# A change to a kernel

A Trainium2 kernel in Tile. Each change is traced through the code before it is run; then its result is given, and at the end why.

## The inputs

From the reference program:

~~~python
D_MODEL = 1024
BATCH = 1
SEQ = 512
DEPTH = 2
N_MIXERS = 2
N_CONV_LAYERS = (DEPTH + 1) // 2
N_MLA_LAYERS = DEPTH // 2
N_DENSE_LAYERS = (DEPTH + 1) // 2
N_MOE_LAYERS = DEPTH // 2
CONV_WIDTH = 3
N_HEADS = 8
QK_NOPE_DIM = 128
QK_ROPE_DIM = 64
QK_HEAD_DIM = QK_NOPE_DIM + QK_ROPE_DIM
V_HEAD_DIM = 128
Q_LORA_RANK = 384
KV_LORA_RANK = 256
ROPE_THETA = 10000.0
Q_BLOCK = 128
D_FF_DENSE = 2816
N_EXPERTS = 8
TOP_K = 2
D_FF_EXPERT = 2048
EPS = 1e-6
kernel_name = "hybrid_shortconv_mla_moe_trunk"
_drawn_inputs = setup_inputs
def setup_inputs(seed: int = 0) -> dict:
    key = jax.random.key(seed)
    ks = jax.random.split(key, 24)
    f32 = jnp.float32
    res_scale = (2 * DEPTH) ** -0.5
    def w(k, shape, fan_in, extra=1.0):
        return jax.random.normal(k, shape, f32) * (fan_in ** -0.5) * extra
    def gain(k, shape):
        return 1.0 + 0.02 * jax.random.normal(k, shape, f32)
    x = jax.random.normal(ks[0], (BATCH, SEQ, D_MODEL), f32)
    start = jax.random.randint(ks[1], (BATCH, 1), 0, 4096, dtype=jnp.int32)
    positions = (start + jnp.arange(SEQ, dtype=jnp.int32)[None, :]).astype(jnp.int32)
    return {
        "x": x,
        "positions": positions,
        "norm_mix": gain(ks[2], (DEPTH, D_MODEL)),
        "norm_ffn": gain(ks[3], (DEPTH, D_MODEL)),
        "conv_w_in": w(ks[4], (N_CONV_LAYERS, D_MODEL, 3 * D_MODEL), D_MODEL),
        "conv_w": w(ks[5], (N_CONV_LAYERS, CONV_WIDTH, D_MODEL), CONV_WIDTH),
        "conv_w_out": w(ks[6], (N_CONV_LAYERS, D_MODEL, D_MODEL), D_MODEL, res_scale),
        "mla_w_down": w(ks[7], (N_MLA_LAYERS, D_MODEL, Q_LORA_RANK + KV_LORA_RANK + QK_ROPE_DIM), D_MODEL),
        "mla_q_a_norm": gain(ks[8], (N_MLA_LAYERS, Q_LORA_RANK)),
        "mla_kv_a_norm": gain(ks[9], (N_MLA_LAYERS, KV_LORA_RANK)),
        "mla_w_uq": w(ks[10], (N_MLA_LAYERS, Q_LORA_RANK, N_HEADS * QK_HEAD_DIM), Q_LORA_RANK),
        "mla_w_ukv": w(ks[11], (N_MLA_LAYERS, KV_LORA_RANK, N_HEADS * (QK_NOPE_DIM + V_HEAD_DIM)), KV_LORA_RANK),
        "mla_q_norm": gain(ks[12], (N_MLA_LAYERS, QK_HEAD_DIM)),
        "mla_k_norm": gain(ks[13], (N_MLA_LAYERS, QK_HEAD_DIM)),
        "mla_w_o": w(ks[14], (N_MLA_LAYERS, N_HEADS * V_HEAD_DIM, D_MODEL), N_HEADS * V_HEAD_DIM, res_scale),
        "ffn_w_gate": w(ks[15], (N_DENSE_LAYERS, D_MODEL, D_FF_DENSE), D_MODEL),
        "ffn_w_up": w(ks[16], (N_DENSE_LAYERS, D_MODEL, D_FF_DENSE), D_MODEL),
        "ffn_w_down": w(ks[17], (N_DENSE_LAYERS, D_FF_DENSE, D_MODEL), D_FF_DENSE, res_scale),
        "moe_router": w(ks[18], (N_MOE_LAYERS, D_MODEL, N_EXPERTS), D_MODEL),
        "moe_w_gate": w(ks[19], (N_MOE_LAYERS, N_EXPERTS, D_MODEL, D_FF_EXPERT), D_MODEL),
        "moe_w_up": w(ks[20], (N_MOE_LAYERS, N_EXPERTS, D_MODEL, D_FF_EXPERT), D_MODEL),
        "moe_w_down": w(ks[21], (N_MOE_LAYERS, N_EXPERTS, D_FF_EXPERT, D_MODEL), D_FF_EXPERT, res_scale),
    }
def setup_inputs(seed=0):
    import zlib
    import numpy as np
    out = dict(_drawn_inputs(seed))
    spreads = {}
    factors = {'norm_ffn': 2.747,
     'mla_q_a_norm': 8.0,
     'mla_kv_a_norm': 7.525,
     'mla_q_norm': 8.0,
     'mla_k_norm': 8.0}
    for name, (base, spread) in spreads.items():
        noise = np.random.default_rng([zlib.crc32(name.encode()), seed]).standard_normal(out[name].shape)
        drawn = base * np.exp(spread * noise) if base else spread * noise
        out[name] = __import__('jax').numpy.asarray(drawn.astype(out[name].dtype))
    for name, factor in factors.items():
        out[name] = (out[name] * factor).astype(out[name].dtype)
    return out
~~~

## The kernel

This version passes the check below. Parts that the changes do not touch are left out, as marked.

~~~python
import math
from contextlib import ExitStack
from functools import partial
from itertools import chain
import concourse.bass as bass
import concourse.tile as tile
from concourse import mybir
from concourse.bass import ds
from concourse._compat import with_exitstack
F32 = mybir.dt.float32
F32R = mybir.dt.float32r
BF16 = mybir.dt.bfloat16
# ... lines 13 to 18 left out
P = 128
T = 512
D = 1024
NB = D // P
# ... lines 23 to 25 left out
NE = 8
# ... lines 27 to 45 left out
class Stream:
# ... lines 47 to 55 left out
    def load(self, parts=None):
        src, w, _, wt = self.chunks[self.n_raw]
        pool, n = self.ring.pop(0)
        self.ring.append((pool, n))
        t = pool.tile([P, wt], F32, name="w_raw", tag="w_raw", bufs=n)
# ... lines 61 to 70 left out
    def split_hi(self):
        k = self.n_split
        _, w, lo_dt, wt = self.chunks[k]
# ... lines 74 to 77 left out
    def split_lo(self):
        k = self.n_lo
        _, w, lo_dt, wt = self.chunks[k]
# ... lines 81 to 84 left out
    def split(self, parts=None, lag=False):
# ... lines 86 to 91 left out
        _, w, lo_dt, wt = self.chunks[k]
# ... lines 93 to 118 left out
    def block(self):
        if self.j == TW:
            self.chunk()
            self.j = 0
        s = slice(self.j * P, (self.j + 1) * P)
        self.j += 1
        return self.hi[self.k][:, s], self.lo[self.k][:, s]
class Blocks:
    def __init__(self, tiles):
        self.tiles = tiles
# ... lines 129 to 131 left out
def hybrid_trunk_kernel(ctx, tc, xT_in, pos_in, vecs_in, rope_g, invf_in, ident_in, cst_in, info_in, dslot_in,
                        tab_init, w_a, w_hp, w_o, router_in, w_moe, out):
    nc = tc.nc
    mm = nc.tensor.matmul
# ... lines 136 to 154 left out
    xT = right(xtctx, "xtpool").tile([P, NB, T], F32, name="xT")
    xpool = right(xctx, "xpool")
    ws = Stream(nc, right(wctx, "rpool"), right(wctx, "wpool"), chunks, 1, 2)
    ws.limit = n_dense
    ws.raw_limit = n_dense
# ... lines 160 to 162 left out
    for kb in range(NB):
# ... lines 164 to 183 left out
    rhl = cpool.tile([P, NB, 2 * NE], F32R, name="rhl")
    def constants(pool):
# ... lines 186 to 190 left out
        rt = pool.tile([P, NB, NE], F32, name="rt", bufs=1)
# ... lines 192 to 200 left out
        tt(rt, rt, vec[:, V_FFN1:V_FFN1 + NB][:, :, None].to_broadcast([P, NB, NE]), ALU.mult)
# ... lines 202 to 218 left out
    def rows3(pss, n, xh, xl, xb=None):
        at = [(ps, kc) for ps in pss for kc in range(n)]
        while at:
            m = min(len(at), TW - ws.j % TW)
            part, at = at[:m], at[m:]
            w = [ws.block() for _ in part]
            if xb is None:
                for (ps, kc), (wh, wl) in zip(part, w):
                    mm(ps, wh, xh[:, kc, :], start=kc == 0, stop=False)
                    mm(ps, wh, xl[:, kc, :], start=False, stop=False)
                    mm(ps, wl, xh[:, kc, :], start=False, stop=kc == n - 1)
                continue
            for (ps, kc), (wh, _) in zip(part, w):
                mm(ps, wh, xh[:, kc, :], start=kc == 0, stop=False)
                mm(ps, wh, xl[:, kc, :], start=False, stop=False)
            for (ps, kc), (_, wl) in zip(part, w):
                mm(ps, wl, xb[:, kc, :], start=False, stop=kc == n - 1)
# ... lines 236 to 255 left out
    def split_x(xs, kb, g, pool, xb=None):
        xh, xl, acc = xs
# ... lines 258 to 262 left out
    def tok_sums(ps, acc):
        for tb in range(TB):
            mm(ps[:, tb:tb + 1], acc[:, tb * P:(tb + 1) * P], ones[:, 0:1], start=True, stop=True)
    rctx = ExitStack()
    rope_pool = rctx.enter_context(tc.tile_pool(name="rope", bufs=1))
    with tc.tile_pool(name="dn", bufs=1) as dn, tc.tile_pool(name="dt", bufs=2) as dt, \
            tc.tile_pool(name="dps", bufs=8, space=PSUM) as dps:
        def psum():
            return dps.tile([P, T], F32, name="ps", tag="ps")
        def norm_bcast(acc):
            ps = psum()
            mm(ps, ones, acc, start=True, stop=True)
# ... lines 275 to 283 left out
        ps = psum()
        for i in range(10):
            mm(ps, warm[:, 0:P], warm, start=i == 0, stop=i == 9)
        xs = new_xs()
        xb = dn.tile([P, NB, T], BF16, name="xb")
        rows0 = [psum() for _ in range(3)]
        first = chain(ws.split(parts[0]), ws.split(parts[1]))
        ws.manual = True
        for kb in range(NB):
# ... lines 293 to 295 left out
            split_x(xs, kb, V_MIX0, dt, xb)
            w = [ws.block() for _ in rows0]
            for ps, (wh, _) in zip(rows0, w):
                mm(ps, wh, xs[0][:, kb, :], start=kb == 0, stop=False)
                mm(ps, wh, xs[1][:, kb, :], start=False, stop=False)
            for ps, (_, wl) in zip(rows0, w):
                mm(ps, wl, xb[:, kb, :], start=False, stop=kb == NB - 1)
        list(first)
        ws.manual = False
# ... lines 305 to 311 left out
        for i in range(NB):
            pc, pu, pb = rows0 if i == 0 else [psum() for _ in range(3)]
            if i:
                rows3([pc, pu, pb], NB, xs[0], xs[1], xb)
            if i == 0:
                r = norm_bcast(xs[2])
# ... lines 318 to 336 left out
        xs = new_xs()
        xb = dn.tile([P, NB, T], BF16, name="xb")
        for fos in PAIRS:
            rows = [psum() for _ in fos]
            rows3(rows, NB, gh, gl, gb)
            for fo, ps in zip(fos, rows):
                tt(xT[:, fo, :], ps, xT[:, fo, :], ALU.add)
                split_x(xs, fo, V_FFN0, dt, xb)
        for half in range(2):
# ... lines 346 to 348 left out
            for f in range(11):
                pg, pu = psum(), psum()
                rows3([pg, pu], NB, xs[0], xs[1], xb)
                if half == 0 and f == 0:
                    r = norm_bcast(xs[2])
                g = dt.tile([P, T], F32, name="t1")
                tt(g, pg, r, ALU.mult)
                act(g, g, AF.Silu)
                u = dt.tile([P, T], F32, name="t2")
                tt(u, pu, r, ALU.mult)
                tt(u, u, g, ALU.mult)
                nc.scalar.copy(ah[:, f, :], u)
                tt(al[:, f, :], u, ah[:, f, :].bitcast(F32), ALU.subtract)
                nc.scalar.copy(ab[:, f, :], u)
            if half == 1:
                xs = new_xs()
            for fos in PAIRS:
                rows = [psum() for _ in fos]
                rows3(rows, 11, ah, al, ab)
                for fo, ps in zip(fos, rows):
                    tt(xT[:, fo, :], ps, xT[:, fo, :], ALU.add)
                    if half == 1:
                        split_x(xs, fo, V_MIX1, dt)
    man = ExitStack()
    man.enter_context(tc.manual_schedule())
    ws.manual = True
    list(ws.load())
    mctx = ExitStack()
    mp = mctx.enter_context(tc.tile_pool(name="mp", bufs=1))
    mps = mctx.enter_context(tc.tile_pool(name="mps", bufs=8, space=PSUM))
    mt = mctx.enter_context(tc.tile_pool(name="mt", bufs=2))
    m1ctx = ExitStack()
    m1 = m1ctx.enter_context(tc.tile_pool(name="m1", bufs=1))
    def psum():
        return mps.tile([P, T], F32, name="ps", tag="ps")
    def small(shape, name, bufs=2):
        return spool.tile([P] + shape, F32, name=name, tag=f"s_{name}", bufs=bufs)
    def bc(ap, shape):
        return ap[:, :, None].to_broadcast(shape)
    def split_ps(hi, lo, ps, g=None):
        if g is None:
            return [lambda: nc.scalar.copy(hi, ps), lambda: tt(lo, ps, hi.bitcast(F32), ALU.subtract)]
        return [lambda: act(hi, ps, AF.Copy, scale=g),
                lambda: stt(lo, ps, g, hi.bitcast(F32), op0=ALU.mult, op1=ALU.subtract)]
    def split_next(n=4):
        k = ws.n_split
        w = ws.chunks[k][1]
        ws.hi[k], ws.lo[k] = [ws.pool.tile([P, CW], dt, name=t, tag=t, bufs=2)
                              for t, dt in (("w_hi", F32R), ("w_lo", ws.chunks[k][2]))]
        ws.n_split += 1
        ws.n_lo += 1
        def step(i):
            c = slice(i * w // n, (i + 1) * w // n)
            hi, raw = ws.hi[k][:, c], ws.raw[k][:, c]
            nc.scalar.copy(hi, raw)
            def low():
                tt(ws.lo[k][:, c], raw, hi.bitcast(F32), ALU.subtract)
                if i == n - 1:
                    del ws.raw[k]
                    if ws.n_raw < ws.raw_limit:
                        list(ws.load())
            return [low]
        return [partial(step, i) for i in range(n)]
    slot, due = [0], []
    def emit(*items):
        now = []
        for f in items:
            for n, stage in enumerate(f() or ()):
                now.append((slot[0] + 1 + n, stage))
        ready = [x for x in due if x[0] <= slot[0]]
        due[:] = [x for x in due if x[0] > slot[0]] + now
        for _, stage in sorted(ready, key=lambda x: x[0]):
            stage()
        slot[0] += 1
    ch = mp.tile([P, 5, T], F32R, name="ch")
    cl = mp.tile([P, 5, T], F32R, name="cl")
    acc_q = m1.tile([P, T], F32, name="acc_q")
    m = cpool.tile([P, 12], F32, name="m12")
    rs = cpool.tile([P, 12], F32, name="rs12")
    r1sq = cpool.tile([P, 4], F32, name="r1sq")
    ssr = cpool.tile([P, 4], F32, name="ssr")
    sc2 = cpool.tile([P, 8], F32, name="sc2")
    r1, s_cq, s_ckv = rs[:, 0:4], rs[:, 4:8], rs[:, 8:12]
    def down_mm():
# ... lines 433 to 440 stand in the diff
        def high():
            act(ch[:, i, :], ps, AF.Copy, scale=col(g))
            act(sq, ps, AF.Square)
        def low():
            stt(cl[:, i, :], ps, col(g), ch[:, i, :].bitcast(F32), op0=ALU.mult, op1=ALU.subtract)
            if sq is not acc:
                tt(acc, acc, sq, ALU.add)
        return [high, low]
    def token_scale(c, acc, n):
        ps = psum()
        tok_sums(ps[:, 0:4], acc)
        mc = m[:, c:c + 4]
        if c:
            tt(mc, ps[:, 0:4], r1sq, ALU.mult)
            ts(mc, mc, 1.0 / n, EPS, op0=ALU.mult, op1=ALU.add)
        else:
            ts(mc, ps[:, 0:4], 1.0 / n, EPS, op0=ALU.mult, op1=ALU.add)
        rsqrt_s(rs[:, c:c + 4], mc)
        if c:
            tt(rs[:, c:c + 4], rs[:, c:c + 4], r1, ALU.mult)
        else:
            tt(r1sq, r1, r1, ALU.mult)
    def rope(dst, src, nh, which, t0=0, nt=TB, tt=tt):
        t = [tables[:, which, i, t0:t0 + nt, None, :].to_broadcast([P, nt, nh, 32]) for i in range(4)]
        a = mt.tile([P, 4, 32], F32, name="ra", bufs=1).rearrange("p (t h) d -> p t h d", h=nh)
        b = mt.tile([P, 4, 32], F32, name="rb2", bufs=1).rearrange("p (t h) d -> p t h d", h=nh)
        x1, x2 = src[:, :, :, 0:32], src[:, :, :, 32:64]
        tt(a, x1, t[0], ALU.mult)
        tt(b, x2, t[1], ALU.mult)
        tt(dst[:, :, :, 0:32], a, b, ALU.subtract)
        tt(a, x2, t[2], ALU.mult)
        tt(b, x1, t[3], ALU.mult)
        tt(dst[:, :, :, 32:64], a, b, ALU.add)
    b8 = [P, TB, 2]
    class Pair:
        def __init__(s, hp):
            s.hp = hp
            s.n_h, s.n_o = (0, 1, 2, 4)[hp], (3, 5, 6, 7)[hp]
            s.qT, s.kT, s.qr, s.kr, s.p = {}, {}, {}, {}, {}
        def begin(s):
            s.q_sb = mp.tile([P, TB, 2, 192], F32, name="q_sb")
            s.k_sb = mp.tile([P, TB, 2, P], F32, name="k_sb")
            s.v = [mt.tile([P, TB, 2, P], F32R, name=n) for n in ("vh", "vl")]
            s.ssq, s.ssk = small([TB, 2], "ssq"), small([TB, 2], "ssk")
        def arenas(s):
            s.o = [t[:, 2 * (s.hp % 2):2 * (s.hp % 2) + 2, :] for t in o_ar]
            s.qr = [t[:, 0, :] for t in qk_ar]
            s.kr = [[t[:, 1, :], t[:, 2, :]] for t in qk_ar]
            s.qTl = [t[:, 3, :] for t in qk_ar]
        def kv(s, tb):
            wh, wl = ws.hi[NA + s.n_h], ws.lo[NA + s.n_h]
            t_s = slice(tb * P, (tb + 1) * P)
            ps = psum()
            for kc in range(2):
                w_s = slice(1152 + kc * 512, 1152 + (kc + 1) * 512)
                mm(ps, ch[:, 3 + kc, t_s], wh[:, w_s], start=kc == 0, stop=False)
                mm(ps, ch[:, 3 + kc, t_s], wl[:, w_s], start=False, stop=False)
                mm(ps, cl[:, 3 + kc, t_s], wh[:, w_s], start=False, stop=kc == 1)
            pv = ps.rearrange("p (h k d) -> p h k d", h=2, k=2)
            hi, lo = split_ps(s.v[0][:, tb], s.v[1][:, tb], pv[:, :, 1, :], s_ckv[:, tb:tb + 1])
            def high():
                nc.scalar.copy(s.k_sb[:, tb], pv[:, :, 0, :])
                for h in range(2):
                    junk = mt.tile([P, 192], F32, name="junk", bufs=1)
                    act(junk[:, 0:P], pv[:, h, 0, :], AF.Square, accum_out=s.ssk[:, tb, h:h + 1])
                hi()
            return [high, lo]
        def q(s, tb):
            wh, wl = ws.hi[NA + s.n_h], ws.lo[NA + s.n_h]
            t_s = slice(tb * P, (tb + 1) * P)
            ps = psum()[:, 0:384]
            for kc in range(3):
                w_s = slice(kc * 384, (kc + 1) * 384)
                mm(ps, ch[:, kc, t_s], wh[:, w_s], start=kc == 0, stop=False)
                mm(ps, ch[:, kc, t_s], wl[:, w_s], start=False, stop=False)
                mm(ps, cl[:, kc, t_s], wh[:, w_s], start=False, stop=kc == 2)
            def copy():
                nc.scalar.copy(s.q_sb[:, tb], ps.rearrange("p (h d) -> p h d", h=2))
                for h in range(2):
# ... lines 520 to 522 left out
        def k_scales(s):
# ... lines 524 to 536 left out
        def k_scaled(s):
            for h in range(2):
                tt(s.k_sb[:, :, h, :], s.k_sb[:, :, h, :], s.a_k[:, :, h:h + 1].to_broadcast([P, TB, P]), ALU.mult)
        def q_rope(s, i):
# ... lines 541 to 544 left out
        def q_scales(s):
# ... lines 546 to 552 left out
        def transposed(s, dst, src, g=None):
            ps = psum()
            for tb in range(TB):
                nc.tensor.transpose(ps[:, tb * P:(tb + 1) * P], src(tb), ident)
            return split_ps(dst[0], dst[1], ps, g)
        def tr_kr(s, h):
            return s.transposed(s.kr[h], lambda tb: s.krh[:, tb, h].rearrange("p u d -> p (u d)"))
        def tr_qr(s):
            ps = psum()
            for tb in range(TB):
                nc.tensor.transpose(ps[:, tb * P:(tb + 1) * P], s.qro[:, tb], ident)
            own = [slice(64 * h, 64 * h + 64) for h in range(2)]
            def high():
                for h in range(2):
                    nc.scalar.copy(s.qr[h][own[h], :], ps[own[h], :])
            def low():
                for h in range(2):
                    tt(s.qr[h][own[1 - h], :], ps[own[h], :], s.qr[h][own[h], :].bitcast(F32), ALU.subtract)
            return [high, low]
        def tr_k(s, h):
            s.kT[h] = [mt.tile([P, T], F32R, name=n) for n in ("kTh", "kTl")]
            return s.transposed(s.kT[h], lambda tb: s.k_sb[:, tb, h, :], col(V_KN))
        def tr_q(s, h):
            s.qT[h] = [mt.tile([P, T], F32R, name="qTh"), s.qTl[h]]
            return s.transposed(s.qT[h], lambda tb: s.q_sb[:, tb, h, 0:P], col(V_QN))
        def scores(s, h, qb):
            n = (qb + 1) * P
            q_s = slice(qb * P, n)
            ps = psum()
            i = 0
            for a, b in ((0, 0), (0, 1), (1, 0)):
                mm(ps[:, 0:n], s.qT[h][a][:, q_s], s.kT[h][b][:, 0:n], start=i == 0, stop=False)
                i += 1
            for k in s.kr[h]:
                mm(ps[:, 0:n], s.qr[h][:, q_s], k[:, 0:n], start=False, stop=False)
            mm(ps[:, q_s], ident_b, mask_b, start=False, stop=True)
            sc = ps[:, 0:n]
            mx, rsum = small([1], "mx", 4), small([1], "rsum", 4)
            sq_ap = s.s_q[:, qb, h:h + 1]
            p = s.p[h, qb] = mt.tile([P, T], F32, name="p", bufs=4)[:, 0:n]
            def high():
                nc.vector.tensor_reduce(mx, sc, axis=AX.X, op=ALU.max)
                ts(mx, mx, sq_ap, -1.0, op0=ALU.mult, op1=ALU.mult)
            def exp():
                act(p, sc, AF.Exp, bias=mx, scale=sq_ap, accum_out=rsum)
            def scale():
                nc.vector.reciprocal(rsum, rsum)
                ts(p, p, rsum, None, op0=ALU.mult)
            return [high, exp, scale]
        def probs(s, h, qb):
            p = s.p.pop((h, qb))
            if qb == 0:
                s.pt = [mp.tile([P, TB, T], F32R, name=n) for n in ("pth", "ptl")]
            n = (qb + 1) * P
            q_s = slice(qb * P, n)
            pt = psum()
            for kb in range(qb + 1):
                nc.tensor.transpose(pt[:, kb * P:(kb + 1) * P], p[:, kb * P:(kb + 1) * P], ident)
            hi, lo = [t[:, 0:qb + 1, q_s] for t in s.pt]
            return split_ps(hi, lo, pt[:, 0:n].rearrange("p (k q) -> p k q", q=P))
        def values(s, h):
            ps = psum()
            vh, vl = s.v
            for kb in range(TB):
                k_s = slice(kb * P, T)
                mm(ps[:, k_s], vh[:, kb, h, :], s.pt[0][:, kb, k_s], start=kb == 0, stop=False)
                mm(ps[:, k_s], vh[:, kb, h, :], s.pt[1][:, kb, k_s], start=False, stop=False)
                mm(ps[:, k_s], vl[:, kb, h, :], s.pt[0][:, kb, k_s], start=False, stop=kb == TB - 1)
            return split_ps(s.o[0][:, h, :], s.o[1][:, h, :], ps)
        def out_mm(s, ps, fo):
            wh, wl = ws.hi[NA + s.n_o], ws.lo[NA + s.n_o]
            for h in range(2):
                b_s = slice((2 * fo + h) * P, (2 * fo + h + 1) * P)
                mm(ps, wh[:, b_s], s.o[0][:, h, :], start=h == 0, stop=False)
                mm(ps, wh[:, b_s], s.o[1][:, h, :], start=False, stop=False)
                mm(ps, wl[:, b_s], s.o[0][:, h, :], start=False, stop=h == 1)
        def out_row(s, fo):
            ps = psum()
            s.out_mm(ps, fo)
            return [lambda: tt(xT[:, fo, :], ps, xT[:, fo, :], ALU.add)]
    pairs = [Pair(hp) for hp in range(4)]
    p0, p1 = pairs[0:2]
# ... lines 635 to 642 stand in the diff
        for tb in range(TB):
            nc.tensor.transpose(pst[:, tb * 64:(tb + 1) * 64], kr_raw[0:64, tb * P:(tb + 1) * P], ident[0:64, 0:64])
        def copy():
            nc.vector.tensor_copy(kr_t, pst[:, 0:256].rearrange("p (t d) -> p t d", t=TB))
        def rest():
            rope(kr, kr_t[:, :, None, :], 1, 1)
            for tb in range(TB):
                junk = mt.tile([P, 192], F32, name="junk", bufs=1)
                act(junk[:, 0:64], kr_t[:, tb, :], AF.Square, accum_out=ssr[:, tb:tb + 1])
            tt(ssr, ssr, r1sq, ALU.mult)
        return [copy, rest]
    def kv_scale():
        token_scale(8, acc_kv, 256)
        tt(sc2[:, 4:8], s_ckv, s_ckv, ALU.mult)
    def q_scale():
        token_scale(4, acc_q, 384)
        tt(sc2[:, 0:4], s_cq, s_cq, ALU.mult)
    kr_raw = mt.tile([P, T], F32, name="kr_raw", tag="p", bufs=4)
    kr_t = m1.tile([P, TB, 64], F32, name="kr_t")
# ... lines 662 to 702 stand in the diff
                  W=(4, 6, 7, 8, 17, 21, 22, 24))] * 2,
           dict(n=16, S=(0, 1, 2, 3, 8, 9, 10, 11), T=(4, 5, 6, 7, 12, 13, 14, 15), V=11, W=(3, 5, 7, 9))]
    def later(f, *args):
        return lambda: [partial(f, *args)]
    def plan(hp):
        cur, nxt, prv, y = pairs[hp], pairs[hp + 1] if hp < 3 else None, pairs[hp - 1] if hp else None, lay[hp]
        f = [[] for _ in range(y["n"])]
        def put(i, *fs):
            f[i].extend(fs)
        if prv:
            put(2, partial(prv.values, 1))
            put(0 if nxt else 3, *tr(cur, "k1", "q1"))
            put(1 if nxt else 4, *tr(cur, "kr1"))
        put(y["V"], partial(cur.values, 0))
        for i, (n_s, n_t) in enumerate(zip(y["S"], y["T"])):
            put(n_t, partial(cur.probs, *divmod(i, TB)))
# ... lines 719 to 726 stand in the diff
            put(7, *tr(nxt, "k0"))
            put(8, later(nxt.q_rope, 1), *tr(nxt, "kr0"))
            put(9, later(nxt.q_scales))
            put(11, *tr(nxt, "q0"))
            put(12, *tr(nxt, "qr"))
        elif nxt:
            put(1, nxt.begin, kv[hp + 1][0])
            put(3, kv[hp + 1][1])
            put(4, kv[hp + 1][2])
            put(5, kv[hp + 1][3])
            put(6, later(nxt.k_scales))
            put(7, q[hp + 1][0])
            put(8, q[hp + 1][1])
            put(10, q[hp + 1][2])
            put(10, later(nxt.k_scaled))
            put(11, q[hp + 1][3])
            put(9, later(nxt.q_rope, 0))
            put(12, later(nxt.q_rope, 1))
            put(13, *tr(nxt, "k0"))
            put(14, *tr(nxt, "kr0"))
            put(17, *tr(nxt, "q0"))
            put(21, later(nxt.q_scales))
            put(23, *tr(nxt, "qr"))
            for i, fo in zip((12, 15, 18, 19, 21, 22, 25, 26), o):
                put(i, fo)
        else:
            for i, fo in zip((5, 6, 7, 9, 13, 14), o):
                put(i, fo)
        return f
    todo = []
    for hp in range(4):
        for i, fs in enumerate(plan(hp)):
            if i in lay[hp]["W"]:
                todo = todo or split_next()
                fs = fs + [todo.pop(0)]
            emit(*fs)
    emit(partial(pairs[2].out_row, 6))
    emit(partial(pairs[2].out_row, 7))
    emit()
    emit(partial(pairs[3].values, 1))
    while due:
        emit()
    acc = xpool.tile([P, T], F32, name="acc")
    mctx.close()
    rctx.close()
    mraw = ctx.enter_context(tc.tile_pool(name="mraw", bufs=1, reuse_waits="tile"))
    wmoe = ctx.enter_context(tc.tile_pool(name="wmoe", bufs=1, reuse_waits="tile"))
    fp = ctx.enter_context(tc.tile_pool(name="fp", bufs=2, reuse_waits="tile"))
    octx, pctx = ExitStack(), ExitStack()
    ot = octx.enter_context(tc.tile_pool(name="ot", bufs=2, reuse_waits="tile"))
    lps = pctx.enter_context(tc.tile_pool(name="lps", bufs=1, space=PSUM, reuse_waits="tile"))
    ops = pctx.enter_context(tc.tile_pool(name="ops", bufs=6, space=PSUM, reuse_waits="tile"))
    plt = lps.tile([P, T], F32, name="plt")
    misc = lps.tile([P, T], F32, name="misc")
    pl = misc[:, 0:64].rearrange("p (t k e) -> p t k e", t=TB, k=2)
    pss = misc[:, 64:64 + TB]
    pc = misc[:, 72:112].rearrange("p (t e) -> p t e", e=NE)
    ws.k, ws.ring, ws.raw_limit = n_dense - 1, [(mraw, 5)] * 5, len(chunks)
    for _ in range(5):
        list(ws.load())
    split = {}
    def logits(fo):
        xh, xl = split.pop(fo)
        mm(plt[0:2 * NE, :], rhl[:, fo, :], xh, start=fo == 0, stop=False)
        mm(plt[0:NE, :], rhl[:, fo, 0:NE], xl, start=False, stop=fo == NB - 1)
    ws.pool, ws.ahead, ws.limit, ws.manual = wmoe, 2, len(chunks), True
    pieces = ws.split([256] * 8, True)
    for fo in range(NB):
        ps = ops.tile([P, T], F32, name="ps", tag="ps")
        pairs[3].out_mm(ps, fo)
        if fo >= 2:
            logits(fo - 2)
        tt(xT[:, fo, :], ps, xT[:, fo, :], ALU.add)
        xh = ot.tile([P, T], F32R, name="xhr", bufs=3)
        xl = ot.tile([P, T], F32R, name="xlr", bufs=3)
        nc.scalar.copy(xh, xT[:, fo, :])
        if fo > 0:
            pxh, pxl = split[fo - 1]
            tt(pxl, xT[:, fo - 1, :], pxh.bitcast(F32), ALU.subtract)
        split[fo] = xh, xl
        sq = acc if fo == 0 else ot.tile([P, T], F32, name="sq", tag="sq")
        act(sq, xT[:, fo, :], AF.Square)
        if 0 < fo < NB - 1:
            nc.gpsimd.tensor_tensor(acc, acc, sq, ALU.add)
        if fo < NB - 1:
            next(pieces)
    tt(xl, xT[:, NB - 1, :], xh.bitcast(F32), ALU.subtract)
# ... lines 814 to 816 left out
    tr = [[None, quarter(part, 1)] for part in "hl"]
    hps = []
    def rows_mm(i, ps=None):
        hf, tb = divmod(i, TB)
        ps = ps or ops.tile([P, T], F32, name="ps", tag="ps")
# ... lines 822 to 824 left out
    def rows_ev(i):
        hf, tb = divmod(i, TB)
        hi, lo = tr[0][hf][:, tb, :], tr[1][hf][:, tb, :]
# ... lines 828 to 830 left out
        hf, tb = divmod(i, TB)
# ... lines 832 to 836 left out
    logits(NB - 2)
    logits(NB - 1)
# ... lines 839 to 847 left out
    for tb in range(TB):
        nc.tensor.transpose(misc[:, tb * 2 * NE:(tb + 1) * 2 * NE], lgt[:, tb * P:(tb + 1) * P],
                            ident[0:2 * NE, 0:2 * NE])
    for tb in range(TB):
        t_s = slice(tb * P, (tb + 1) * P)
        mm(pss[:, tb:tb + 1], acc[:, t_s], ones[:, 0:1], start=tb == 0, stop=tb == TB - 1)
    rows_mm(5)
    idle = lps.tile([P, T], F32, name="plt")
    def keep_warm(n):
        for _ in range(n):
            mm(idle, ones_b, ones_b[:, None, :].to_broadcast([P, TB, P]), start=True, stop=True)
# ... lines 859 to 863 left out
    class Expert:
# ... lines 865 to 873 left out
        def find(s, e):
            ps = tps.tile([P, T], F32, name="tp", tag="tp")[:, 0:16].rearrange("p (k h i) -> p k h i", k=2, h=2)
            for k, c in enumerate((0, 3 + 3 * e)):
                for hf in range(s.nh):
                    for tb in range(TB):
                        mm(ps[0:s.hc, k, hf, 0:3], s.oh[:, tb, hf * s.hc:(hf + 1) * s.hc], info[:, tb, c:c + 3],
# ... lines 880 to 902 left out
        def load_mm(s, g):
            if g == 0:
                s.hold()
            f0, f1 = g, g + 1 if g < LOADS - 1 else NB
# ... lines 907 to 912 left out
        def load_ev(s, g):
            f0, f1 = g, g + 1 if g < LOADS - 1 else NB
# ... lines 915 to 920 left out
        def hidden_mm(s, f):
# ... lines 922 to 926 left out
            for w, x, n in ((hi, s.xe, 2 * s.cap), (lo, s.xb, s.cap)):
                for i in range(2):
                    for kc in range(NB):
                        b = (i * NB + kc) * P
                        mm(s.ps[:, i, 0:n], w[:, b:b + P], x[:, kc], start=w is hi and kc == 0,
                           stop=w is lo and kc == NB - 1)
# ... lines 933 to 947 left out
        def down_mm(s, k):
            hi, lo = s.chunk()
            kq = k % 4
            if s.nh == 1:
                if kq == 0:
                    s.dp = gps.tile([P, 2, T], F32, name="gu", tag="gu")[0:s.cap, 0]
                for j in range(4):
                    for part in range(2):
                        mm(s.dp, s.ae[:, 4 * kq + j, part, :], hi[:, j * T:(j + 1) * T],
                           start=kq + j + part == 0, stop=False)
                for j in range(4):
                    mm(s.dp, s.ab[:, 4 * kq + j, :], lo[:, j * T:(j + 1) * T], start=False, stop=kq + j == 6)
                return
            if kq == 0:
                s.dp = [gps.tile([P, 2, T], F32, name="gu", tag="gu") for _ in range(2)]
            for qs in ((0, 1), (2, 3)) if kq == 3 else ((0, 1, 2, 3),):
                for w, x, n in ((hi, s.ae, 2 * s.cap), (lo, s.ab, s.cap)):
                    for q in qs:
                        for j in range(4):
                            b = j * T + q * P
                            mm(s.dp[q // 2][:, q % 2, 0:n], w[:, b:b + P], x[:, 4 * kq + j],
                               start=w is hi and kq + j == 0, stop=w is lo and kq + j == 6)
        def down_add(s, half):
            if half == 0:
                if s.nh == 1:
                    s.yt = late[0].tile([P, 2, D], F32, name="yt", bufs=1)
                else:
                    s.y = late[0].tile([P, NB, CAP], F32, name="y")[:, :, 0:s.cap]
# ... lines 976 to 998 left out
    ws.grow(ctx.enter_context(tc.tile_pool(name="mraw2", bufs=1, reuse_waits="tile")), 1)
# ... lines 1000 to 1010 left out
    for part in range(2):
        tr[part][0] = quarter("hl"[part], 0)
# ... lines 1013 to 1018 left out
    ts(m4, pss, 1.0 / D, EPS, op0=ALU.mult, op1=ALU.add)
# ... lines 1020 to 1030 left out
    mm(pc, tri, sel, start=True, stop=False)
    for tb in range(TB):
        mm(pc[:, tb + 1:, :], ones_b, sel[:, tb:tb + 1, :].to_broadcast([P, TB - tb, NE]), start=False, stop=tb == TB - 1)
# ... lines 1034 to 1044 left out
    for tb in range(TB):
        ts(oh1[:, tb], iota[:, 0:c0], pos[:, tb, 0:1], None, op0=ALU.is_equal)
    ex[0].select(pos[:, :, 0:1])
    xe2 = ep.tile([P, NB, 2, 2, CAP], F32R, name="xe", bufs=1)
    xb2 = ep.tile([P, NB, 2, CAP], BF16, name="xb", bufs=1)
# ... lines 1050 to 1056 left out
    for part, op in enumerate((ALU.bypass, ALU.add)):
        for hf in range(2):
            nc.gpsimd.dma_start(hrow.rearrange("(t p) d -> p t d", p=P)[:, :, hf * T:(hf + 1) * T],
                                tr[part][hf].bitcast(F32), accum_op=op)
    picked = {}
    def pick(f, part):
        if part == 0:
            picked[f] = ops.tile([P, T], F32, name="ps", tag="ps")[:, 0:c0]
        for tb in range(TB):
            mm(picked[f], tr[part][f // 4][:, tb, (f % 4) * P:(f % 4 + 1) * P], oh1[:, tb],
               start=part == 0 and tb == 0, stop=part == 1 and tb == TB - 1)
    pick(0, 0)
    for f in range(NB):
        if f < NB - 1:
# ... lines 1071 to 1115 left out
        at = tmp([NO], "at")
        nc.vector.tensor_reduce(at, eq, axis=AX.X, op=ALU.add)
        tt(perm, at[:, None, :].to_broadcast([P, NO, NO]), place[:, :, None].to_broadcast([P, NO, NO]), ALU.is_equal)
        tt(eq, perm, iota[:, None, NS - 1:NE - 1].to_broadcast([P, NO, NO]), ALU.mult)
        nc.vector.tensor_reduce(at, eq, axis=AX.X, op=ALU.add)
# ... lines 1121 to 1159 left out
        at = fp.tile([P, 2], F32, name="row2f", bufs=1)[0:last.cap]
# ... lines 1161 to 1174 left out
    for e in range(NE):
        x, nxt, prv = ex[e], ex[e + 1] if e + 1 < NE else None, ex[e - 1] if e else None
        for c in range(24):
            storing = prv and prv.nh == 2 and 0 < c < 5
            loading = nxt and NF <= c < NF + LOADS
            if storing:
                prv.store_mm(c - 1)
            if loading:
                nxt.load_mm(c - NF)
# ... lines 1184 to 1190 left out
            else:
                x.down_mm(c - NF)
# ... lines 1193 to 1196 left out
                if c % 4 == 3:
                    (x.down_add if nxt else last_store)((c - NF) // 4)
            if storing:
                prv.store_ev(c - 1)
            if loading:
                nxt.load_ev(c - NF)
# ... lines 1203 to 1206 left out
            if not nxt and c == 11:
# ... lines 1208 to 1216 left out
            if e == 0:
# ... lines 1218 to 1223 left out
                if c in (2, 3):
                    nxt.select(posn[:, :, 0:1], (2 * c - 4, 2 * c - 3))
# ... lines 1226 to 1234 left out
            if nxt and c == (3 if prv and prv.nh == 1 else 6):
                nxt.find(e + 1)
                nxt.gather()
# ... lines 1238 to 1240 left out
    with tc.For_i(0, any_extra, 3):
# ... lines 1242 to 1247 left out
        slot = ep.tile(sh3, F32, name="slot", bufs=1)
# ... lines 1249 to 1257 left out
        for tb in range(TB):
# ... lines 1259 to 1262 left out
        with tc.For_i(0, NE, 1) as e:
            n_chunk = nc.values_load(extra[0:1, ds(e, 1)], min_val=0, max_val=3)
            with tc.For_i(0, n_chunk, 1) as i:
# ... lines 1266 to 1286 left out
                for k in range(NB):
                    x.down_mm(k)
# ... lines 1289 to 1292 left out
                    x.store_ev(g)
                    if g % 2:
                        x.store(g // 2)
def rope_tables(tc, cpool, mt, pos_in, invf_in, rope_g):
    nc = tc.nc
    act = nc.scalar.activation
    tt = nc.vector.tensor_tensor
    ts = nc.vector.tensor_scalar
    stt = nc.vector.scalar_tensor_tensor
    rg = cpool.tile([P, 128], F32, name="rg")
    nc.sync.dma_start(rg, rope_g)
    posi = cpool.tile([P, TB], I32, name="posi")
    nc.sync.dma_start(posi, pos_in)
    invf = cpool.tile([P, 32], F32, name="invf")
    nc.sync.dma_start(invf, invf_in)
    posf = cpool.tile([P, TB], F32, name="posf")
    nc.vector.tensor_copy(posf, posi)
    sh = [P, TB, 32]
    ang = mt.tile(sh, F32, name="ang")
    k = mt.tile(sh, F32, name="angk")
    tt(ang, posf[:, :, None].to_broadcast(sh), invf[:, None, :].to_broadcast(sh), ALU.mult)
    magic = 1.5 * 2.0 ** 23
    ts(k, ang, 1.0 / (2.0 * math.pi), magic, op0=ALU.mult, op1=ALU.add)
    ts(k, k, -magic, None, op0=ALU.add)
    rest = 2.0 * math.pi
    for i in range(6):
        q = 2.0 ** (-3 - 6 * i)
        piece = math.floor(rest / q) * q if i < 5 else rest
        rest -= piece
        stt(ang, k, -piece, ang, op0=ALU.mult, op1=ALU.add)
    lim = 3.1415925
    ts(ang, ang, lim, -lim, op0=ALU.min, op1=ALU.max)
    sin = mt.tile(sh, F32, name="sin")
    cos = mt.tile(sh, F32, name="cos")
    act(sin, ang, AF.Sin)
    act(cos, ang, AF.Sin, scale=0.5)
    tt(cos, cos, cos, ALU.mult)
    ts(cos, cos, -2.0, 1.0, op0=ALU.mult, op1=ALU.add)
    tab = cpool.tile([P, 2, 4, TB, 32], F32, name="ropetab")
    for w in range(2):
        g1 = rg[:, w * 64:w * 64 + 32][:, None, :].to_broadcast(sh)
        g2 = rg[:, w * 64 + 32:w * 64 + 64][:, None, :].to_broadcast(sh)
        tt(tab[:, w, 0], cos, g1, ALU.mult)
        tt(tab[:, w, 1], sin, g2, ALU.mult)
        tt(tab[:, w, 2], cos, g2, ALU.mult)
        tt(tab[:, w, 3], sin, g1, ALU.mult)
    return tab
def _host(inp):
    import numpy as np
    a = {k: np.asarray(v) for k, v in inp.items()}
    f = np.float32
    def fm(v):
        return np.ascontiguousarray(v.reshape(-1, P).T)
    def blocks(w):
        k, n = w.shape
        return w.reshape(k // P, P, n // P, P).transpose(2, 0, 1, 3)
    def pack(b):
        b = b.reshape(-1, TW, P, P)
        return b.transpose(0, 2, 1, 3).reshape(-1, P, TW * P)
    x = a["x"][0]
    xT = np.ascontiguousarray(x.T.reshape(NB, P, T).transpose(1, 0, 2))
    pos = np.ascontiguousarray(a["positions"].reshape(TB, P).T)
    qn, kn = a["mla_q_norm"][0], a["mla_k_norm"][0]
    vecs = np.concatenate([fm(a["norm_mix"][0]), fm(a["norm_ffn"][0]), fm(a["norm_mix"][1]), fm(a["norm_ffn"][1]),
                           fm(a["conv_w"][0][0]), fm(a["conv_w"][0][1]), fm(a["conv_w"][0][2]),
                           fm(a["mla_q_a_norm"][0]), fm(a["mla_kv_a_norm"][0]), fm(qn[:128]), fm(kn[:128])], 1)
    assert vecs.shape == (P, NV)
    rope_g = np.ascontiguousarray(np.broadcast_to(np.concatenate([qn[128:], kn[128:]])[None], (P, 128)))
    invf = np.ascontiguousarray(np.broadcast_to(
        (10000.0 ** (-np.arange(0, 64, 2) / 64.0)).astype(f)[None], (P, 32)))
    ident = np.eye(P, dtype=f)
    ci = blocks(a["conv_w_in"][0])
    ci = np.stack([ci[8:16], ci[16:24], ci[0:8]], 1)
    ci = np.concatenate([ci[0].transpose(1, 0, 2, 3).reshape(-1, P, P), ci[1:].reshape(-1, P, P)])
    co = blocks(a["conv_w_out"][0]).reshape(-1, P, P)
    g, u, d = (blocks(a[n][0]) for n in ("ffn_w_gate", "ffn_w_up", "ffn_w_down"))
    ff = []
    for h in range(2):
        s = slice(11 * h, 11 * h + 11)
# ... lines 1372 to 1378 stand in the diff
    w_hp = np.concatenate([uq, ukv], 2)
    w_o = blocks(a["mla_w_o"][0]).reshape(NB, 4, 2, P, P).transpose(1, 0, 2, 3, 4)
    w_o = pack(w_o.reshape(-1, P, P))
    router = np.ascontiguousarray(a["moe_router"][0].reshape(NB, P, NE).transpose(1, 0, 2))
    w_moe = np.empty((NE, 24, P, TW * P), f)
    for e in range(NE):
        g, u = (blocks(a[n][0, e]) for n in ("moe_w_gate", "moe_w_up"))
        w_moe[e, :16] = pack(np.stack([g, u], 1).reshape(-1, P, P))
        w_moe[e, 16:] = (a["moe_w_down"][0, e].reshape(4, 4, P, 2, T).transpose(3, 0, 2, 1, 4).reshape(8, P, TW * P))
    w_moe = w_moe.reshape(NE * 24, P, TW * P)
    tri = np.triu(np.ones((P, P), f), 1)
    causal = np.where(np.arange(P)[None, :] <= np.arange(P)[:, None], 0.0, -1e30).astype(f)
    ebase = np.broadcast_to((np.arange(NE) * ROWS - 1).astype(f)[None], (P, NE))
    lower = np.arange(NE)[None, :] < np.arange(NE)[:, None]
    least = np.broadcast_to(np.where(lower, f(0), np.finfo(f).tiny).reshape(1, 64), (P, 64))
    tok = np.arange(T, dtype=f).reshape(TB, P).T
    iota = np.broadcast_to(np.arange(1, CAP + 1, dtype=f)[None], (P, CAP))
    info = np.zeros((P, TB, 3), f)
    info[:, :, 0] = np.arange(P)[:, None]
    info[:, :, 1] = (np.arange(TB) * P)[None]
    info[:, :, 2] = 1.0
    dslot = (T + np.arange(2) * HC + np.arange(P)[:, None]).astype(f)
    short = np.broadcast_to((CAP - np.array(CAPS)).astype(f)[None], (P, NE))
    place = np.broadcast_to(np.array(RANKS, f)[None], (P, NO))
    cst = np.ascontiguousarray(np.concatenate([tri, causal, ebase, least, tok, short, place, iota], 1))
    tab = np.zeros((NE * ROWS, 16), np.int32)
    tab[:, 1] = T + np.arange(NE * ROWS) % CAP
    return dict(xT_in=xT, pos_in=pos, vecs_in=vecs, rope_g=rope_g, invf_in=invf, ident_in=ident, cst_in=cst,
                info_in=info, dslot_in=dslot, tab_init=tab, w_a=w_a, w_hp=w_hp, w_o=w_o,
                router_in=router, w_moe=w_moe)
def kernel(**inputs):
    import concourse.bacc as _bacc
    import concourse.tile as _tile
    import numpy as _np
    from concourse.bass_utils import run_bass_kernel_spmd as _run
    nc = _bacc.Bacc("TRN2", target_bir_lowering=False, num_devices=1)
    arrays, args = {}, {}
    for name, a in _host(inputs).items():
        a = _np.ascontiguousarray(a)
        arrays[name] = a
        args[name] = nc.dram_tensor(name, a.shape, mybir.dt.from_np(a.dtype), kind="ExternalInput").ap()
    args["out"] = nc.dram_tensor("out", (T + CAP, D), F32, kind="ExternalOutput").ap()
    with _tile.TileContext(nc) as tc:
        hybrid_trunk_kernel(tc, **args)
    r = _run(nc, [arrays], core_ids=[0])
    return _np.ascontiguousarray(r.results[0]["out"][:T]).reshape(1, T, D)
~~~

## The check

Each version is built for the chip and then run in the instruction-level simulator with its race detector on. The run must end, and the outputs must be finite and agree with the reference within bounds. A version can fail by a data race, a semaphore race, a deadlock, NaN or inf, wrong values, a read of memory that it has not written, or a refusal by the build. The simulator fills memory that was never written with NaN and refuses most reads of bytes that still belong to an earlier tile. Tile gives a tile its slot at its first write; tiles of one tag take their slots in the order in which the code first writes them, while other ready work may be reordered; a deadlock over slots is found when the kernel is built.

## Change 1, to the kernel above

~~~diff
--- before.py
+++ after.py
@@ -433,8 +433,19 @@
         ps = psum()
         rows3([ps], NB, xs[0], xs[1])
         return ps
-    def down(i):
-        ps = down_mm()
+    def first_two():
+        pss = [psum() for _ in range(2)]
+        w = [[ws.block() for _ in range(NB)] for _ in pss]
+        for kcs in (range(NB - 1), (NB - 1,)):
+            for ps, blocks in zip(pss, w):
+                for kc in kcs:
+                    wh, wl = blocks[kc]
+                    mm(ps, wh, xs[0][:, kc, :], start=kc == 0, stop=False)
+                    mm(ps, wh, xs[1][:, kc, :], start=False, stop=False)
+                    mm(ps, wl, xs[0][:, kc, :], start=False, stop=kc == NB - 1)
+        return kr_row(pss[0]) + down(0, pss[1])
+    def down(i, ps=None):
+        ps = ps or down_mm()
         acc = acc_q if i < 3 else acc_kv
         sq = acc if i in (0, 3) else mt.tile([P, T], F32, name="sq", tag="p", bufs=4)
         g = V_QA + i
@@ -635,8 +646,7 @@
     def tr(p, *names):
         return [partial(getattr(p, "tr_" + n[:-1]), int(n[-1])) if n[-1].isdigit() else getattr(p, "tr_" + n)
                 for n in names]
-    def kr_row():
-        ps = down_mm()
+    def kr_row(ps):
         return [lambda: nc.scalar.copy(kr_raw, ps)]
     def kr_transposed():
         pst = psum()
@@ -662,41 +672,39 @@
     kr = mp.tile([P, TB, 1, 64], F32, name="kr")
     kv, q = [[[partial(g, tb) for tb in range(TB)] for g in gs] for gs in ([p.kv for p in pairs], [p.q for p in pairs])]
     emit(*split_next())
-    emit(kr_row)
+    emit(first_two)
     emit(partial(token_scale, 0, xs[2], D))
     acc_kv = xpool.tile([P, T], F32, name="acc")
-    emit(partial(down, 3))
+    emit(partial(down, 1))
     emit(kr_transposed)
     emit(*split_next())
-    emit(partial(down, 4))
-    emit()
-    emit()
-    emit(partial(down, 0))
-    emit(kv_scale)
+    emit(partial(down, 2))
     emit(*split_next())
     p0.begin()
-    emit(partial(down, 1))
-    emit(kv[0][0])
-    emit(kv[0][1])
-    emit(partial(down, 2))
+    emit(partial(down, 3))
+    emit(partial(down, 4), q_scale)
     w = split_next()
-    emit(kv[0][2], w[0])
-    emit(kv[0][3], w[1])
+    emit(q[0][0], w[0])
+    emit(q[0][1], w[1])
+    emit(q[0][2], w[2], kv_scale)
+    emit(q[0][3], w[3], partial(p0.q_rope, 0))
     o_ar = [quarter(part, 0) for part in "hl"]
     qk_ar = [quarter(part, 1) for part in "hl"]
     for p in pairs:
         p.arenas()
-    emit(q[0][0], q_scale, w[2])
-    emit(q[0][1], p0.k_scales, w[3])
-    emit(q[0][2])
-    emit(q[0][3], p0.k_scaled)
+    emit(kv[0][0])
+    emit(kv[0][1], partial(p0.q_rope, 1))
+    emit(kv[0][2], *tr(p0, "q0"))
+    emit(kv[0][3], *tr(p0, "q1"))
     p1.begin()
-    emit(kv[1][0])
-    emit(*tr(p0, "k0", "k1"), partial(p0.q_rope, 0), partial(p0.q_rope, 1))
-    emit(*tr(p0, "kr0", "q0"), kv[1][1], p0.q_scales)
-    emit(*tr(p0, "qr", "kr1", "q1"))
-    emit(kv[1][2])
-    emit(kv[1][3])
+    emit(*tr(p0, "qr"), kv[1][0])
+    emit(kv[1][1], p0.k_scales)
+    emit(kv[1][2], p0.q_scales)
+    emit(kv[1][3], p0.k_scaled)
+    emit(*tr(p0, "k0"), q[1][0])
+    emit(*tr(p0, "kr0", "k1"))
+    emit(q[1][1])
+    emit(q[1][2])
     m1ctx.close()
     lay = [dict(n=15, S=(0, 1, 2, 3, 7, 8, 9, 10), T=(4, 5, 6, 7, 11, 12, 13, 14), V=11, W=(6, 9, 11, 13)),
            *[dict(n=28, S=(0, 3, 6, 9, 14, 17, 20, 23), T=(4, 7, 10, 13, 18, 21, 24, 27), V=16,
@@ -719,8 +727,8 @@
             f[n_s].insert(0 if nxt and hp else len(f[n_s]), partial(cur.scores, *divmod(i, TB)))
         o = [partial(prv.out_row, fo) for fo in range(NB)] if prv else None
         if hp == 0:
-            for i, tb in ((0, 0), (2, 1), (4, 2), (5, 3)):
-                put(i, q[1][tb])
+            put(1, q[1][3])
+            put(3, *tr(cur, "kr1"))
             put(1, later(nxt.k_scales))
             put(3, later(nxt.k_scaled))
             put(5, later(nxt.q_rope, 0))
@@ -1372,7 +1380,7 @@
         ff.append(np.stack([g[s], u[s]], 1).reshape(-1, P, P))
         ff.append(d[:, s].reshape(-1, P, P))
     wd = a["mla_w_down"][0]
-    md = blocks(np.concatenate([wd[:, 640:], wd[:, 640:], wd[:, 384:640], wd[:, :384]], 1)).reshape(-1, P, P)
+    md = blocks(np.concatenate([wd[:, 640:], wd[:, 640:], wd[:, :640]], 1)).reshape(-1, P, P)
     w_a = pack(np.concatenate([ci, co] + ff + [md]))
     uq = a["mla_w_uq"][0].reshape(3, P, 4, 384).transpose(2, 1, 0, 3).reshape(4, P, 1152)
     ukv = a["mla_w_ukv"][0].reshape(2, P, 4, 512).transpose(2, 1, 0, 3).reshape(4, P, 1024)
~~~

### Trace

**Step 1. The diff, hunk by hunk.**
- Hunk 1: `first_two` takes two `psum()` tiles (pool `mps`, tag `ps`, 8 bufs) and 16 weight blocks. `down` gains an optional `ps`.
- Hunk 2: `kr_row` takes its `ps`.
- Hunk 3: the opening emits are reordered. The down rows run kr, 0, 1, 2, 3, 4. Pair 0's q work precedes its kv work. `kv[1][0..3]` are placed before pair 0's k transposes, and `q[1][0..2]` move ahead of the plan. Tags touched include `w_hi`, `w_lo`, `w_raw`, `p`, `acc`, `q_sb`, `k_sb`, `vh`, `vl`.
- Hunk 4: in `plan(0)`, `q[1][3]` goes to index 1 and pair 0's `kr1` to index 3.
- Hunk 5: the host column order becomes kr, kr, 0:640.

**Step 2. Does the host order match the issue order?** `md` holds 128 kr columns, then five blocks of 128: three of q, then two of kv. The kernel issues kr and `down(0)` in `first_two`, then 1, 2, 3, 4. `down` writes `ch[:, i]`, with i < 3 going to `acc_q`, and `q` reads `ch[:, kc]` for kc 0..2 while `kv` reads `ch[:, 3 + kc]`. The two orders agree.

**Step 3. Chunks.** `pack` groups TW blocks, and the MoE packing (256 blocks in 16 chunks) gives TW = 16. Ahead of `md` stand 192 + 64 + 2·(176 + 88) = 784 blocks, which is 49 chunks, so `md` is chunks 49, 50 and 51. `first_two` takes exactly chunk 49; rows 1 and 2 take chunk 50; rows 3 and 4 take chunk 51. In the old order `kv[0][0]` needs chunk 52 after three `split_next` calls, so those calls split 50, 51 and 52. In the new order the second call (51, into the slot of 49) follows `first_two`, the third (52, slot of 50) follows `down(2)`, and the fourth (53, slot of 51) follows `down(4)`. Each reused `w_hi`/`w_lo` slot has had its last reader issued. The second call's deferred lows run in the emit of `down(2)`, so a raw load can be issued before the third call.

**Step 4. Accumulation in `first_two`.** Trips: kc 0..6 into bank A, kc 0..6 into bank B, kc 7 into A, kc 7 into B. `start` is true at kc 0 on the first matmul only, and `stop` at kc 7 on the last. The groups interleave, and the Trainium skill's PSUM page warns that a second `first_mm` in the same bank clears the first group's bits. Here each tile is [128, 512] fp32, one full 2 KiB bank, so each clear stays within its own group.

**Step 5. Stage slots.** Numbering the emits from s0: s0 split; s1 `first_two`; s2 `token_scale`; s3 `down(1)`; s4 `kr_transposed`; s5 split; s6 `down(2)`; s7 split; s8 `down(3)`; s9 `down(4)` with `q_scale`; s10–s13 `q[0][0..3]`, with `kv_scale` at s12; s14–s17 `kv[0][0..3]`; s18 `tr_qr` and `kv[1][0]`; s19 `kv[1][1]` and `k_scales`; s20 `kv[1][2]` and `q_scales`; s21 `kv[1][3]` and `k_scaled`; s22 `tr k0` and `q[1][0]`; s23 `tr kr0`, `k1`.

`first_two` returns three stages: the kr copy at s2, row 0's `high` at s3 and its `low` at s4. `kr_raw` is thus written before the transposes of s4. Row 2's `low` falls at s8, before `q_scale` at s9 reads `acc_q`. Row 4's `low` falls at s11, before `kv_scale` at s12 reads `acc_kv`. `r1sq` is written at s2, ahead of its uses. `acc_kv` is first written at s9, after the s2 read of `xs[2]`. These orders hold.

**Step 6. Is `q_sb` free for pair 1?** `s.q_sb = mp.tile([P, TB, 2, 192], F32, name="q_sb")` comes from `mp`, opened with `bufs=1`. Pair 0's copies end at s14, its `q_rope` calls are at s13 and s15, and `tr q0` and `q1` are at s16 and s17. Pair 1's first write is `q[1][0]`'s copy at s23. All pair 0 reads come earlier.

**Step 7. Is `k_sb` free for pair 1?** `s.k_sb = mp.tile([P, TB, 2, P], F32, name="k_sb")` is also in `mp`, one slot, and both pairs make it by the same line and name. Pair 1's first write is in `kv[1][0]`'s `high`: `nc.scalar.copy(s.k_sb[:, tb], pv[:, :, 0, :])`. `kv[1][0]` is issued at s18, so that `high` is due at s19.

Pair 0's accesses: `kv[0][3]`'s `high` writes at s18. `k_scaled` reads and rewrites at s21: `tt(s.k_sb[:, :, h, :], s.k_sb[:, :, h, :], ...)`. `tr_k` reads at s22 (`k0`) and s23 (`k1`). Three uses therefore come after pair 1's first write.

In the old code `kv[1][0]` was one emit ahead of `*tr(p0, "k0", "k1")`. Because `emit` runs its items before its due stages, both transposes preceded the write. The new order loses that by four emits.

**Step 8. Can the write merely wait?** The slot is given at p1's first write and is released only after all accessors of p0's `k_sb`, the last being the `k1` transpose at s23. So the ScalarE copy of s19 must wait for TensorE's s23. The Trainium skill states that the ScalarE and VectorE queues are strict FIFO.

Behind that copy, in the same `high`, sits `hi()`, which writes `s.v[0]` of pair 1. At s20 `kv[1][0]`'s `lo` on VectorE reads that `hi`, and it stands before the s21 `k_scaled` on VectorE. `k_scaled` must precede `tr k0` and `k1`, which read its result. The cycle is: copy s19 → release by `k1` → `k_scaled` → `lo` s20 → `hi()` → copy s19.

Could reordering undo it? This section is under `tc.manual_schedule()`, entered at `man.enter_context`, and no printed line before these emits leaves it. Could `k_sb` have two slots? `mp` has `bufs=1` and the tile call gives no `bufs`. The cycle stands.

**Step 9. Remaining places.** `vh`/`vl` come from `mt` with two bufs, one set per pair, which fits. `kr1` at plan index 3 precedes `plan(0)`'s first h = 1 scores at index 7, and `q[1][3]` at index 1 still uses chunk 53. `ps = ps or down_mm()` takes the form already used in `rows_mm`. The bodies of `k_scales` and `q_scales` are left out and no claim rests on them.

**Step 10. Weighing.** The arithmetic, weight order and stage order of the new down rows hold. The one fault is the single `k_sb` slot: pair 1's first write is placed before pair 0's last reads, and the release depends on work queued behind that write. It is certain in the written order and is met at build, before any value is produced. The forecast is a deadlock over slots.

Verdict before the run: it deadlocks (chance of passing: 4 in 100).

### Result

The version deadlocked.

~~~text
DeadlockException: Deadlock detected!
Tile w_raw_4370 (needed by I-4371, InstDMACopy from kernel.py::64) is waiting for a slot of tag 'w_raw' (without tag= or offset=, a tile's tag is its name) of pool 'rpool' (bufs=2); all of that tag's slots are held by w_raw_3710, w_raw_3855.
Tile k_sb_3920 (needed by I-3968, InstTensorCopy from kernel.py::513) is waiting for a slot of tag 'k_sb' (without tag= or offset=, a tile's tag is its name) of pool 'mp' (bufs=1); all of that tag's slots are held by k_sb_3674.
If the tiles on a line above must be live at the same time, raise bufs= for their tag or give some of them another tag.
  line 1429, in kernel: with _tile.TileContext(nc) as tc:
~~~

## Trying a fix

Steps 7 and 8 found this fault. The second line is it: `k_sb_3920` is pair 1's tile, `k_sb_3674` pair 0's, and I-3968 `kv[1][0]`'s copy. The `w_raw_4370` wait likely follows, from splits queued behind that copy. Pair 1's first `k_sb` write must follow `tr k1`.

~~~diff
--- before.py
+++ after.py
@@ -698,12 +698,12 @@
     emit(kv[0][3], *tr(p0, "q1"))
     p1.begin()
-    emit(*tr(p0, "qr"), kv[1][0])
-    emit(kv[1][1], p0.k_scales)
-    emit(kv[1][2], p0.q_scales)
-    emit(kv[1][3], p0.k_scaled)
-    emit(*tr(p0, "k0"), q[1][0])
-    emit(*tr(p0, "kr0", "k1"))
-    emit(q[1][1])
-    emit(q[1][2])
+    emit(*tr(p0, "qr"))
+    emit(q[1][0], p0.k_scales)
+    emit(q[1][1], p0.q_scales)
+    emit(q[1][2], p0.k_scaled)
+    emit(*tr(p0, "k0"), kv[1][0])
+    emit(*tr(p0, "kr0", "k1"), kv[1][1])
+    emit(kv[1][2])
+    emit(kv[1][3])
     m1ctx.close()
     lay = [dict(n=15, S=(0, 1, 2, 3, 7, 8, 9, 10), T=(4, 5, 6, 7, 11, 12, 13, 14), V=11, W=(6, 9, 11, 13)),
~~~

`kv[1][0]`'s copy is now due at s23, where `emit` first issues `tr k1`; every pair 0 use of `k_sb` precedes it. `q[1][0]`'s copy at s20 follows the `q1` transpose of s17, so `q_sb` stays free. `kv[1][3]`'s `high` at s26 precedes pair 1's `k_scales`. No space is added. The left-out `k_scales` may hide a slot for `krh` whose last reader, `kr1`, comes at plan index 3; that should wait rather than cycle. Chance of passing: 85 in 100.

The patched version passed the check.

The run confirms that the patched order builds without a deadlock and passes; the patched version was not run on a chip. The patch cures the fault and adds no space. It gives up the change's placing of `kv[1][0..3]` ahead of pair 0's `k0` transpose, though `kv[1][0]` is still issued ahead of `k1`. It puts `q[1][0..2]` there instead, and keeps `first_two`, the new down rows and the later `kr1`. The forecast's words on `krh` guess at left-out lines, and the run does not show how many slots `krh` has.

## Why change 1 failed

The rule is that with one slot, the next tile's first write waits for the last use of the tile before it, so no such use may depend on work queued behind that write. It comes from `bufs=1` of pool `mp`, the order in which `emit` issues items and stages, and the message. That `tc.manual_schedule()` keeps the written order is judged from its name and from this deadlock.

On a chip. The build stops while the instructions are being ordered, so no program exists and nothing reaches a chip.

The original kernel issued `*tr(p0, "k0", "k1")` in the emit after `kv[1][0]`. There `emit` runs its items before its due stages, so the reads came first.

On a chip. The build stops while the instructions are being ordered, so no program exists and nothing reaches a chip.

The trace in hindsight. The forecast was right, by the cause that the message names. Steps 7 and 8 decided it, and they hold. Step 8 rests partly on a left-out line, since the binding of `tt` and `stt` in the main kernel is not printed, and the message does not show that VectorE link. The result settles the doubt whether the builder could reorder past the wait. The trace did not foresee the `w_raw` line, which likely follows from the same block. Steps 2 to 5, on the down rows, are supported by the patched version, which keeps `first_two` and the new column order.

To carry over. When a change moves a next pair's work forward under `tc.manual_schedule()`, compare the first write of each `bufs=1` tile with the last use of its predecessor, counting deferred stages and the rule that `emit` runs its items before its due stages. Where the write comes first, ask whether any of those uses depends on work queued behind it.
